# A change to a kernel

A Trainium2 kernel in raw Bass. Each change is traced through the code before it is run; then its result is given, and at the end why.

## The inputs

From the reference program:

~~~python
D_MODEL = 1024
BATCH = 1
SEQ = 512
DEPTH = 2
DEC_BATCH = 8
DEC_SEQ = 1
PAST_LEN = 4096
PAGE_SIZE = 128
N_EVEN = (DEPTH + 1) // 2
N_ODD = DEPTH // 2
D_A = D_MODEL // 2
D_B = D_MODEL // 2
N_HEADS = 8
HEAD_DIM = D_A // N_HEADS
N_KV_HEADS = 2
Q_PER_KV = N_HEADS // N_KV_HEADS
IDX_HEADS = 8
IDX_DIM = 64
TOPK_MAX = 256
Q_BLOCK = 128
N_BUCKETS = 32
REL_MAX_EXACT = N_BUCKETS // 2
REL_MAX_DIST = 128
RG_BLOCKS = 8
RG_BLOCK = D_B // RG_BLOCKS
RG_CONV = 4
RG_C = 8.0
D_C = D_MODEL
CHUNK = 128
C_GROUPS = 8
C_GROUP_DIM = D_C // C_GROUPS
D_FF = 256 * ((8 * D_MODEL // 3 + 255) // 256)
FFN_CONV = 3
EPS = 1e-6
AB_SPLITS = (N_HEADS * HEAD_DIM, N_KV_HEADS * HEAD_DIM, N_KV_HEADS * HEAD_DIM,
             IDX_HEADS * IDX_DIM, IDX_DIM, IDX_HEADS, D_B, D_B)
P_AB = sum(AB_SPLITS)
kernel_name = 'hybrid_dsa_rglru_gmlp_step'
~~~

The reference program's inputs, by name, type and shape:

~~~text
x_prompt: float32 [1, 512, 1024]
x_sample: float32 [8, 1, 1024]
cache_k: float32 [1, 320, 128, 2, 64]
cache_v: float32 [1, 320, 128, 2, 64]
cache_idx_k: float32 [1, 320, 128, 64]
state_rglru_h: float32 [1, 8, 512]
state_rglru_conv: float32 [1, 8, 3, 512]
state_ffn_conv: float32 [2, 8, 2, 2816]
page_table: int32 [8, 32]
norm_mix: float32 [2, 1024]
norm_ffn: float32 [2, 1024]
norm_final: float32 [1024]
rel_bias: float32 [32, 8]
w_in_ab: float32 [1, 1024, 2376]
w_out_ab: float32 [1, 1024, 1024]
rg_conv_w: float32 [1, 4, 512]
rg_conv_b: float32 [1, 512]
rg_wa: float32 [1, 8, 64, 64]
rg_ba: float32 [1, 512]
rg_wx: float32 [1, 8, 64, 64]
rg_bx: float32 [1, 512]
rg_lambda: float32 [1, 512]
w_in_c: float32 [1, 1024, 2048]
b_in_c: float32 [1, 2048]
sgu_norm: float32 [1, 1024]
sgu_w: float32 [1, 8, 128, 128]
sgu_b: float32 [1, 8, 128]
w_out_c: float32 [1, 1024, 1024]
ffn_w_up: float32 [2, 1024, 5632]
ffn_conv_w: float32 [2, 3, 2816]
ffn_conv_b: float32 [2, 2816]
ffn_w_down: float32 [2, 2816, 1024]
~~~

## The kernel

This version passes the check below. Parts that the changes do not touch are left out, as marked.

~~~python
import math
from contextlib import ExitStack
import numpy as np
import concourse.bass as bass
from concourse import mybir
ACT = mybir.ActivationFunctionType
ALU = mybir.AluOpType
AX = mybir.AxisListType
F32 = mybir.dt.float32
F32R = mybir.dt.float32r
BF16 = mybir.dt.bfloat16
I32 = mybir.dt.int32
P = 128
D = 1024
KT_D = D // P
SEQ, DEC = 512, 8
T = SEQ + DEC
HT = T // 2
EPS = 1e-6
D_FF = 2816
NF = D_FF // P
# ... lines 22 to 24 left out
S0, G0 = {}, {}
_s = _g = 0
for _n, _groups, _per in STAGES:
    S0[_n], G0[_n] = _s, _g
# ... lines 29 to 39 left out
GW = 2 + SEQ + 3 * DEC
def vec_columns():
    at, out = 0, {}
# ... lines 43 to 51 left out
        self.eng, self.sem, self.base, self.n = eng, sem, 0, 0
# ... lines 53 to 63 left out
def build_step(nc, ins, outs):
# ... lines 65 to 67 left out
    with ExitStack() as ctx:
        sem = lambda name: ctx.enter_context(nc.semaphore(name))
        base = 16512
        limit = nc.sbuf_usable_end
        def at(name, shape, dt, offset):
            size = int(np.prod(shape[1:])) * (2 if dt == BF16 else 4)
            assert offset % 32 == 0 and offset + size <= limit, (name, offset, size, limit)
            return nc.alloc_sbuf_tensor_at(name, shape, dt, offset=offset)
# ... lines 76 to 80 left out
        o_tmp = o_h + 2 * NF * T * 4
        o_const = o_tmp + 16640
        res = at("res", [P, KT_D, T], F32, o_res)
        xh = at("xh", [P, KT_D, T], F32R, o_xn)
        xl = at("xl", [P, KT_D, T], F32R, o_xn + KT_D * T * 4)
        w_raw = [at(f"w_raw{i}", [P, 8, 256], F32, o_raw + i * SLAB * 4) for i in range(2)]
        w_h = [at(f"w_h{i}", [P, 8, 256], F32R, o_whl + i * SLAB * 4) for i in range(2)]
        w_l = [at(f"w_l{i}", [P, 8, 256], F32R, o_whl + (2 + i) * SLAB * 4) for i in range(2)]
        hh = at("hh", [P, NF, T], F32R, o_h)
# ... lines 90 to 102 stand in the diff
        o_st = o_const + 1024 + (NVEC * 4 + 31) // 32 * 32
        st = at("st", [P, NF, DEC, 2], F32, o_st)
        ost = at("ost", [P, NF, 2 + 2 * DEC], F32, o_st + 1408)
# ... lines 106 to 108 left out
        qt = at("qt", [P, 4, T], F32, o); o += 8320
        o_qi = o
        qit = at("qit", [P, 4, T], F32, o); o += 8320
        relu_b = [at(f"relu{i}", [P, SEQ], F32, o + 2048 * i) for i in range(3)]
        sw = at("sw", [P, NT, 8], F32, o + 6144); o += 8192
        kid = at("kid", [P, T], F32, o); o += 2080
        kt = at("kt", [P, T], F32, o); o += 2080
        vt = at("vt", [P, T], F32, o); o += 2080
        o_wi = o
        wit = at("wit", [8, T], F32, o); o += 2080
# ... lines 119 to 121 left out
        gg = at("gg", [P, 4, T], F32, o); o += 8320
# ... lines 123 to 151 left out
        before = at("before", [P, P], F32, o); o += 512
# ... lines 153 to 188 left out
        vtc = at("vtc", [P, KT_D, T], F32, o); o += 16640
        ut = at("ut", [P, KT_D, T], F32, o); o += 16640
# ... lines 191 to 196 left out
        yt = at("yt", [P, KT_D, T], F32, o_h)
        ps = ctx.enter_context(nc.psum_tensor("ps", [P, 8, 512], F32))
# ... lines 199 to 207 stand in the diff
        d_x, d_c, d_vec, d_tab, d_scr, d_f0, d_sgu = (sem("d_x"), sem("d_c"), sem("d_vec"), sem("d_tab"),
                                                      sem("d_scr"), sem("d_f0"), sem("d_sgu"))
# ... lines 210 to 220 left out
        gelu_b = sem("gelu_b")
# ... lines 222 to 245 left out
        ats_done = sem("ats_done")
        vtr, vev, mix_mm, z_done, wm_done = sem("vtr"), sem("vev"), sem("mix_mm"), sem("z_done"), sem("wm_done")
# ... lines 248 to 254 stand in the diff
        def grp(parity, tile):
            return ps[:, 4 * parity + 2 * tile:4 * parity + 2 * tile + 2, 0:HT]
        def head_of(m):
            return m // 2 + 4 * (m % 2)
        FILL = {"in_ab": 0, "out_ab": 1, "up0": 2, "in_c": 3, "out_c": 4, "up1": 5}
# ... lines 260 to 269 left out
        def _(sp):
            sp.dma_start(res[:], x_t).then_inc(d_x, 16)
            sp.dma_start(vecs[:], vec).then_inc(d_vec, 16)
            sp.dma_start(st[:], ffn0[0]).then_inc(d_st, 16)
            def load(s, slot, n=8):
                sp.dma_start(w_raw[slot][:, 0:n, :],
                             wstream[s, :, 0:n * 256].rearrange("p (k c) -> p k c", c=256)).then_inc(landed[slot], 16)
            for s in range(10):
                if s >= 2:
# ... lines 279 to 286 stand in the diff
            sp.wait_ge(hst_done, 1)
            sp.dma_start(h_o, hst[:]).then_inc(d_out, 16)
            sp.dma_start(c_o, cst[:]).then_inc(d_out, 16)
            sp.wait_ge(pv_mm, DEC - 1)
            for s in (10, 11):
                load(s, s % 2)
            def load_loop(first, n):
                with sp.Fori(0, n // 2) as i:
                    for r in range(2):
                        s = first + r + i * 2
                        sp.wait_ge(w_hi, s - 1)
                        sp.wait_ge(w_lo, s - 1)
# ... lines 299 to 325 left out
        def _(act):
            ch = Chain(act, astep)
            for dst, src, s in ((ident, c_ident, d_c), (relt, rel, d_tab), (dist, c_dist, d_tab),
                                (flip, c_flip, d_tab), (sdist, c_sdist, d_tab), (pt, pages, d_pt),
                                (bits, c_bits, d_pt), (h0s, h0, d_rgs)):
                act.dma_start(dst[:], src).then_inc(s, 16)
            def split(s, slot, n=8):
                act.wait_ge(landed[slot], 16 * (s // 2 + 1) if isinstance(s, int) else s)
                act.activation(w_h[slot][:, 0:n, :], w_raw[slot][:, 0:n, :], ACT.Copy).then_inc(w_hi, 1)
            def squares(n, g, done):
                return act.activation((acc if g == 0 else sq)[:], res[:, 2 * g:2 * g + 2, :], ACT.Square).then_inc(done, 1)
# ... lines 337 to 343 stand in the diff
                act.activation(xh[:, k, :], source, ACT.Copy).then_inc(x_hi, 1)
            act.wait_ge(d_x, 16)
            for g in range(4):
                if g >= 2:
                    act.wait_ge(acc_done, g - 1)
# ... lines 349 to 351 left out
            for k in range(KT_D):
                fill_high(0, k, xn[k % 3][:], xn_done, k + 1)
            def evac_ab(g):
# ... lines 355 to 377 stand in the diff
                ch.link(act.activation(fneg[:, 0:512], ps[0:8, 4, :], ACT.Copy, scale=-1.0))
                ch.link(act.activation(fneg[:, 512:640], ps[0:8, 5, 0:128], ACT.Copy, scale=-1.0))
                act.dma_start(scratch.ap(), fneg[:]).then_inc(d_scr, 16)
                act.wait_ge(sb_mm, 1)
                act.activation(sbias[:].rearrange("p t h -> p (t h)"), ps[:, 6, 0:NT * 8], ACT.Copy,
                               scale=-1.0).then_inc(sb_ev, 1)
                act.wait_ge(d_scr, 16)
                act.dma_start(tabf[:], bass.AP(scratch.ap().tensor, 0, [[1, P], [640, 8], [1, SEQ]])).then_inc(d_scr, 16)
            def table(m):
                act.wait_ge(tab_mm, m + 1)
                act.activation(tab[:, m, :], ps[:, 4 + m % 2, :], ACT.Copy).then_inc(tab_ev, 1)
            def relu(i):
                nk = P * (i // 8 + 2)
# ... lines 391 to 394 left out
            def evac_unit(u):
                act.wait_ge(tr_done, u + 1)
                if u < NUNITS_I:
                    if u >= 4:
                        act.wait_ge(sc_unit, u - 3)
                    dst, src = ikt[u % 4], ps[:, 4 + u % 2, :]
                else:
# ... lines 402 to 404 left out
                    dst, src = kts[v % 8], ps[:, u % 4, :]
# ... lines 406 to 461 left out
            for i in range(32):
                nk = P * (i // 8 + 1)
# ... lines 464 to 466 left out
                act.activation(pr[i % 2][:, 0:nk], lg[i % 2][:, 0:nk], ACT.Exp, scale=-1.0,
                               bias=nmin[:, i % 2:i % 2 + 1],
# ... lines 469 to 481 left out
            act.activation(atr[:, :, 3 * P:4 * P], ps[:, 5, :].rearrange("p (j c) -> p j c", j=4),
                           ACT.Copy).then_inc(at_ev, 1)
# ... lines 484 to 490 left out
            for k in range(4):
                fill_high(1, 4 + k, atr[:, k, :], ats_done, 2)
            def split_next(s, n=8):
# ... lines 494 to 531 stand in the diff
                name = f"down{layer}"
                for q in range(12):
# ... lines 534 to 547 stand in the diff
            down_stage(0, 2)
            act.dma_start(wm[:], sgu_w).then_inc(d_sgu, 16)
# ... lines 550 to 568 stand in the diff
                if g == 5:
                    norm_root(3)
            for k in range(KT_D):
                act.wait_ge(vtr, k + 1)
                act.activation(vnat[:, k, :], ps[:, k % 4, :], ACT.Copy).then_inc(vev, 1)
                if k >= 1:
                    fill_high(4, k - 1, zz[(k - 1) % 2][:], z_done, k)
# ... lines 576 to 594 stand in the diff
                        out = [ps[:, 4 * parity + 2 * t + h, 0:HT] for h in range(2)]
                        hi = [xhi[:, k0 + k, h * HT:(h + 1) * HT] for h in range(2)]
                        lo = [xlo[:, k0 + k, h * HT:(h + 1) * HT] for h in range(2)]
                        for h in range(2):
                            pe.matmul(out[h], wh, hi[h], start=(first and k == 0), stop=False)
                            pe.matmul(out[h], wh, lo[h], start=False, stop=False)
                        for h in range(2):
# ... lines 602 to 609 stand in the diff
                for h in range(2):
                    for t in range(2):
                        ins = pe.matmul(stat_ps(n)[:, h, :], ones[:], acc[:, t, h * HT:(h + 1) * HT],
                                        start=(t == 0), stop=(t == 1))
                ins.then_inc(stat_mm, 1)
            pe.wait_ge(setup_v, 2)
            stats(0, (acc_done, 3))
            def bias_products():
                pe.wait_ge(d_tab, 64)
                pe.wait_ge(d_c, 16)
                pe.wait_ge(rms_done, 1)
# ... lines 621 to 636 left out
            def index_product(i):
# ... lines 638 to 645 stand in the diff
                    pe.wait_ge(relu_done, i - 3)
                pe.matmul(ps[:, 4 + i % 4, 0:P * (blk + 1)], qit[rows_, h // 2, blk * P:(blk + 1) * P],
                          kid[rows_, 0:P * (blk + 1)], start=True, stop=True).then_inc(idx_mm, 1)
# ... lines 649 to 704 left out
            for g in range(10):
                slot = g % 2
# ... lines 707 to 713 stand in the diff
                        wh = w_h[slot][:, k, t * P:(t + 1) * P]
                        wl = w_l[slot][:, k, t * P:(t + 1) * P]
# ... lines 716 to 719 left out
                        for h in range(2):
                            ins = pe.matmul(ps[:, 2 * t + h, 0:HT], wl, xh[:, k, h * HT:(h + 1) * HT], start=False,
                                            stop=(k == 7))
# ... lines 723 to 730 stand in the diff
            for n in range(8):
# ... lines 732 to 841 left out
            pe.wait_ge(pv_ev, DEC)
# ... lines 843 to 864 stand in the diff
                        q = r % 3
                        if q == 0:
# ... lines 867 to 887 stand in the diff
                    pe.wait_ge(vnorm, k + 1)
# ... lines 889 to 893 left out
                if k >= 1:
# ... lines 895 to 898 left out
                    for n in range(NCH):
                        ins = pe.matmul(ps[:, 4 + j % 4, n * P:(n + 1) * P], vnat[:, j, n * P:(n + 1) * P], wm[:, j, :],
# ... lines 901 to 909 stand in the diff
            tt, ts, stt = dve.tensor_tensor, dve.tensor_scalar, dve.scalar_tensor_tensor
            def split(s, slot, n=8):
# ... lines 912 to 914 left out
            def add_squares(n, g, ready, value):
                dve.wait_ge(ready, value)
                if g >= 2:
                    dve.wait_ge(acc_done, 3 * n + g - 1)
# ... lines 919 to 925 stand in the diff
                for k in range(KT_D):
                    if k >= 3:
                        dve.wait_ge(x_lo, 8 * fill + k - 2)
                    stt(xn[k % 3][:], res[:, k, :], col(gains[0], gains[1] + k), rstd[:], ALU.mult, ALU.mult)\
                        .then_inc(xn_done, 1)
# ... lines 931 to 938 left out
            ts(rows[:], pt[:], 4.0, col("row_mod4", 0), ALU.mult, ALU.add).then_inc(rows_done, 1)
            def evac_ab(g):
# ... lines 941 to 961 stand in the diff
                    if q % 16 == 0:
# ... lines 963 to 966 left out
                    if q % 16 == 15:
                        ts(pick[blk][:], pick[blk][:], -3.2e38, BIG, ALU.is_ge, ALU.mult).then_inc(topk_done, 1)
            def accumulate(i):
# ... lines 970 to 973 left out
                if h == 0:
                    ts(pick[blk][:], r, w, None, ALU.mult).then_inc(score_acc, 1)
                else:
                    dve.wait_ge(score_acc, i)
                    stt(pick[blk][:], r, w, pick[blk][:], ALU.mult, ALU.add).then_inc(score_acc, 1)
            def sample_operands():
# ... lines 980 to 985 left out
                tt(mrow[0:8, :].rearrange("p (b h) -> p b h", h=8),
# ... lines 987 to 994 stand in the diff
                ins.then_inc(q_ready, 1)
            def decay_constants():
                L = [lamt[:, n, :] for n in range(8)]
                lam = vecs[:, VC["rg_lam"]:VC["rg_lam"] + 4]
                stt(L[0], lam, -1.0, lam, ALU.mult, ALU.max).then_inc(sp_z, 1)
                dve.wait_ge(sp_e, 1)
                ts(L[2], L[1], 1.0, None, ALU.add).then_inc(sp_z, 1)
# ... lines 1002 to 1009 left out
                ch.link(ts(L[5], lam, -1.0, 0.0, ALU.mult, ALU.max))
                ch.link(tt(L[4], L[4], L[5], ALU.add))
# ... lines 1012 to 1019 stand in the diff
                    for tap in range(4):
                        w = col("rg_w", 4 * tap + j)
                        for part in range(2):
                            dst = xc[:, j, 0:SEQ] if part == 0 else xc[:, j, SEQ:T]
# ... lines 1024 to 1041 left out
            for g in range(10):
# ... lines 1043 to 1063 left out
                for half in range(2):
# ... lines 1065 to 1067 left out
                    for b in range(DEC):
                        if sample_scored(b) == 2 * g + half:
                            last = score(b)
                evac_ab(g)
                if g >= 4:
                    topk_rounds(q, rounds[g][2])
# ... lines 1074 to 1080 stand in the diff
            def logits_in(b):
                dve.wait_ge(sl_mm, b + 1)
                tt(sl[:, b, :, :], ps[:, 4 + b % 2, 0:NT * 8].rearrange("p (t h) -> p t h", h=8), sbias[:],
                   ALU.add).then_inc(sl_done, 1)
# ... lines 1085 to 1087 left out
            def rg_share(j):
# ... lines 1089 to 1091 left out
                stt(th[:, j, :], th[:, j, :], 2.0, q1[:, j, :], ALU.mult, ALU.mult).then_inc(e_done, 1)
# ... lines 1093 to 1131 left out
            def p_logits(i):
                nk = P * (i // 8 + 1)
# ... lines 1134 to 1139 left out
            def p_turned(i):
                nk = P * (i // 8 + 1)
# ... lines 1142 to 1208 left out
            def add_group(name, g):
                dve.wait_ge(slab_done, S0[name] + (g + 1) * (3 if name[:4] == "down" else 1))
                for t in range(2):
# ... lines 1212 to 1229 stand in the diff
                with dve.Fori(0, NF // 2) as i:
                    ch.enter(i, 4)
                    for r in range(2):
# ... lines 1233 to 1239 stand in the diff
                        n = GW - 2
                        ch.link(ts(t1[:], gbuf[r][:, 0:n], w[0], bias, ALU.mult, ALU.add))
# ... lines 1242 to 1284 stand in the diff
                    dve.wait_ge(x_lo, 32 + k - 1)
                ts(z[:, SEQ:T], vtc[:, k, SEQ:T], sw0[:, k:k + 1], sb0[:, k:k + 1], ALU.mult, ALU.add)
                dve.wait_ge(mix_mm, k + 1)
                ch.link(tt(z[:, 0:SEQ].rearrange("p (n t) -> p n t", n=NCH),
# ... lines 1289 to 1299 stand in the diff
        def _(pool):
            def fill_low(fill, k, source, ready, value):
                pool.wait_ge(x_hi, 8 * fill + k + 1)
                pool.tensor_tensor(xl[:, k, :], source, xh[:, k, :].bitcast(F32), ALU.subtract).then_inc(x_lo, 1)
# ... lines 1304 to 1330 left out
            pool.memset(wax[:], 0.0).then_inc(wax0, 1)
# ... lines 1332 to 1339 stand in the diff
            for j in range(4):
# ... lines 1341 to 1344 left out
            pool.wait_ge(slab_done, 10)
# ... lines 1346 to 1376 left out
            for i in range(32):
# ... lines 1378 to 1380 left out
                pool.tensor_tensor(bm[i % 2][:, 0:P * (blk + 1)], tab[:, m, SEQ - P - P * blk:SEQ], pick[blk][:],
                                   ALU.add).then_inc(bm_done, 1)
# ... lines 1383 to 1385 left out
                    gather(vg, cache_v, b, s_v)
# ... lines 1387 to 1395 stand in the diff
                    pool.wait_ge(d_f0, 16)
                for r in range(2):
                    pool.memset(gbuf[r][:, 0:2], 0.0).then_inc(gbuf_free, 1)
                with pool.Fori(0, NF // 2) as i:
                    for r in range(2):
                        g = G0[f"up{layer}"] + r + i * 2
                        f = layer * NF + r + i * 2
                        trip = gbuf[r][:, 2 + SEQ:].rearrange("p (b c) -> p b c", c=3)
# ... lines 1404 to 1410 stand in the diff
                        pool.tensor_copy(ost[:, bass.ds(r + i * 2, 1), 2:].rearrange("p a (b c) -> p (a b) c", c=2),
# ... lines 1412 to 1426 stand in the diff
    def bucket(n):
# ... lines 1428 to 1436 left out
    before = np.triu(np.ones((P, P), np.float32), 1)
# ... lines 1438 to 1440 left out
def kernel(**a):
# ... lines 1442 to 1444 left out
    def tiles(w):
# ... lines 1446 to 1460 left out
    def up(w):
# ... lines 1462 to 1467 left out
    ident, flip, before, dist, sdist, bits, mod4 = shape_constants()
# ... lines 1469 to 1492 left out
    arrays, ins, outs = {}, [], []
# ... lines 1494 to 1511 left out
~~~

## The check

Each version is built for the chip and then run in the instruction-level simulator with its race detector on. The run must end, and the outputs must be finite and agree with the reference within bounds. A version can fail by a data race, a semaphore race, a deadlock, NaN or inf, wrong values, a read of memory that it has not written, or a refusal by the build. The simulator fills memory that was never written with NaN and refuses most reads of bytes that still belong to an earlier tile. The race detector takes semaphore waits and drains, with what follows from them, as order. Queue order serves between TensorE's matmuls and transposes, except in the row-tile case below; on another engine it does not order a compute instruction's write after an earlier compute instruction's read, whatever the distance. It also counts as data races, when nothing orders them, two engines on one PSUM bank and 32-partition quadrant, reads included; two matmuls from different row tiles of one tiling mode into one bank and quadrant; and two Pool instructions in which different Q7 cores both read or both write the same 16 partitions, the cores being counted from each operand's start partition. A wait on an engine's compute instruction covers its earlier compute instructions. Most reads of SBUF or PSUM bytes last written under another tensor's name are refused, padding included.

## Change 1, to the kernel above

~~~diff
--- before.py
+++ after.py
@@ -90,13 +90,12 @@
         hl = at("hl", [P, NF, T], F32R, o_h + NF * T * 4)
         sq = at("sq", [P, 2, T], F32, o_tmp)
         acc = at("acc", [P, 2, T], F32, o_tmp + 4160)
-        rstd = at("rstd", [P, T], F32, o_tmp + 8320)
-        xn = [at(f"xn{i}", [P, T], F32, o_tmp + 10400 + 2080 * i) for i in range(3)]
+        xn = [at(f"xn{i}", [P, T], F32, o_tmp + 8320 + 2080 * i) for i in range(3)]
+        rstd = at("rstd", [P, T], F32, o_tmp + 14560)
         gbuf = [at(f"gbuf{i}", [P, GW], F32, o_tmp + 2176 * i) for i in range(2)]
         t1 = at("t1", [P, GW - 2], F32, o_tmp + 4352)
         t2 = at("t2", [P, GW - 2], F32, o_tmp + 6528)
-        gel = at("gel", [P, GW - 2], F32, o_tmp + 8704)
-        hf = [at(f"hf{i}", [P, T], F32, o_tmp + 10880 + 2080 * i) for i in range(2)]
+        hf = [at(f"hf{i}", [P, T], F32, o_tmp + 8704 + 2080 * i) for i in range(2)]
         ident = at("ident", [P, P], F32, o_const)
         ones = at("ones", [P, P], F32, o_const + 512)
         vecs = at("vecs", [P, NVEC], F32, o_const + 1024)
@@ -199,9 +198,10 @@
         scratch = nc.dram_tensor("bias_by_distance", (8, 640), F32)
         landed = [sem(f"slab_landed{i}") for i in range(2)]
         w_hi, w_lo, slab_done = sem("w_hi"), sem("w_lo"), sem("slab_done")
-        act_free, dve_free = sem("act_free"), sem("dve_free")
+        a_free, b_free = sem("a_free"), sem("b_free")
         xn_done, x_hi, x_lo = sem("xn_done"), sem("x_hi"), sem("x_lo")
         h_hi, h_lo = sem("h_hi"), sem("h_lo")
+        h_ready = sem("h_ready")
         conv_done, gel_done, st_in, gbuf_free = sem("conv_done"), sem("gel_done"), sem("st_in"), sem("gbuf_free")
         sq_done, acc_done, stat_mm, rms_done, rstd_done = (sem("sq_done"), sem("acc_done"), sem("stat_mm"),
                                                            sem("rms_done"), sem("rstd_done"))
@@ -248,7 +248,10 @@
         vnorm = sem("vnorm")
         y_done = sem("y_done")
         def stat_ps(n):
-            return ps[:, 6:8, 0:HT] if n == 0 else ps[:, 0:2, 0:HT]
+            b = {0: 6, 3: 0, 5: 0}.get(n, 4)
+            return ps[:, b:b + 2, 0:HT]
+        def norm_tile(n):
+            return xn[0] if n == 3 else rstd
         block = ctx.enter_context(nc.Block())
         col = lambda name, n: vecs[:, VC[name] + n:VC[name] + n + 1]
         halves = lambda a: a.rearrange("p (h c) -> p h c", h=2)
@@ -279,8 +282,8 @@
                     sp.wait_ge(w_hi, s - 1)
                     sp.wait_ge(w_lo, s - 1)
                 load(s, s % 2)
-            sp.wait_ge(act_free, 4)
-            sp.wait_ge(dve_free, 4)
+            sp.wait_ge(a_free, 4)
+            sp.wait_ge(b_free, 4)
             sp.dma_start(k_o, kt[:]).then_inc(d_out, 16)
             sp.dma_start(v_o, vt[:]).then_inc(d_out, 16)
             sp.dma_start(ki_o, kid[0:64, :]).then_inc(d_out, 16)
@@ -337,7 +340,7 @@
             def norm_root(n):
                 act.wait_ge(stat_mm, n + 1)
                 act.wait_ge(setup_v, 2)
-                return act.activation(halves(rstd[:]), stat_ps(n), ACT.Sqrt, scale=1.0 / D,
+                return act.activation(halves(norm_tile(n)[:]), stat_ps(n), ACT.Sqrt, scale=1.0 / D,
                                       bias=epsc[:]).then_inc(rms_done, 1)
             def fill_high(fill, k, source, ready, value):
                 act.wait_ge(ready, value)
@@ -355,23 +358,23 @@
                 act.wait_ge(half_done, g + 1)
                 a = grp(0, 0)
                 if g == 0:
-                    act.activation(halves(kid[:]), a, ACT.Copy).then_inc(act_free, 1)
+                    act.activation(halves(kid[:]), a, ACT.Copy).then_inc(a_free, 1)
                 elif g in (1, 2):
-                    act.activation(halves(qit[:, 2 * g - 2, :]), a, ACT.Copy).then_inc(act_free, 1)
+                    act.activation(halves(qit[:, 2 * g - 2, :]), a, ACT.Copy).then_inc(a_free, 1)
                 elif g == 3:
-                    act.activation(halves(vt[:]), a, ACT.Copy).then_inc(act_free, 1)
+                    act.activation(halves(vt[:]), a, ACT.Copy).then_inc(a_free, 1)
                 elif g in (4, 5):
-                    act.activation(halves(qt[:, 2 * g - 8, :]), a, ACT.Copy, scale=-0.125).then_inc(act_free, 1)
+                    act.activation(halves(qt[:, 2 * g - 8, :]), a, ACT.Copy, scale=-0.125).then_inc(a_free, 1)
                 elif g in (6, 7):
                     j = 2 * g - 12
                     act.activation(xr[:, j, 3:3 + HT], a[:, 0, :], ACT.Copy)
                     act.activation(xr[:, j, 3 + HT:3 + SEQ], a[:, 1, 0:SEQ - HT], ACT.Copy)
                     act.activation(xr[:, j, 3 + SEQ:].rearrange("p (b c) -> p b c", c=4)[:, :, 3],
-                                   a[:, 1, SEQ - HT:HT], ACT.Copy).then_inc(act_free, 1)
+                                   a[:, 1, SEQ - HT:HT], ACT.Copy).then_inc(a_free, 1)
                 else:
-                    act.activation(halves(gg[:, 2 * g - 16, :]), a, ACT.Gelu_apprx_tanh).then_inc(act_free, 1)
+                    act.activation(halves(gg[:, 2 * g - 16, :]), a, ACT.Gelu_apprx_tanh).then_inc(a_free, 1)
             def gelu_of(g):
-                act.wait_ge(dve_free, g + 1)
+                act.wait_ge(b_free, g + 1)
                 act.activation(gg[:, 2 * g - 15, :], gg[:, 2 * g - 15, :], ACT.Gelu_apprx_tanh).then_inc(gelu_b, 1)
             def bias_tables():
                 act.wait_ge(f_mm, 1)
@@ -494,38 +497,36 @@
                 if s + 2 < NSLABS:
                     act.wait_ge(slab_done, s + 1)
                     split(s + 2, s % 2, n)
-            def out_stage(name, norm):
-                for g in range(4):
-                    if g < 3:
-                        split_next(S0[name] + g)
-                    act.wait_ge(dve_free, G0[name] + g + 1)
-                    if g >= 2:
-                        act.wait_ge(acc_done, 3 * norm + g - 1)
-                    squares(norm, g, act_free)
+            def fill_scaled(norm, fill, tiles):
+                for k in tiles:
+                    fill_high(fill, k, xn[k % 3][:], xn_done, 8 * (norm if norm < 3 else norm - 1) + k + 1)
+            def group_squares(name, norm, g):
+                act.wait_ge(b_free, G0[name] + g + 1)
+                if g >= 2:
+                    act.wait_ge(acc_done, 3 * norm + g - 1)
+                squares(norm, g, a_free)
+            def out_stage(name, norm, fill):
+                for g in range(3):
+                    split_next(S0[name] + g)
+                    group_squares(name, norm, g)
+                act.wait_ge(slab_done, S0[name] + 4)
+                fill_scaled(norm, fill, (0, 1))
+                group_squares(name, norm, 3)
+                fill_scaled(norm, fill, range(2, KT_D))
                 split_next(S0[name] + 3)
-            def norm_fill(norm, fill):
                 norm_root(norm)
-                for k in range(KT_D):
-                    fill_high(fill, k, xn[k % 3][:], xn_done, 8 * (norm if norm < 3 else norm - 1) + k + 1)
             def up_stage(layer):
                 name = f"up{layer}"
                 with act.Fori(0, NF // 2) as i:
                     for r in range(2):
                         s = S0[name] + r + i * 2
-                        g = G0[name] + r + i * 2
                         f = layer * NF + r + i * 2
                         act.wait_ge(slab_done, s + 1)
-                        act.wait_ge(gbuf_free, f + 1 + 2 * layer)
-                        a = grp(r, 0)
-                        act.activation(gbuf[r][:, 2:2 + HT], a[:, 0, :], ACT.Copy)
-                        act.activation(gbuf[r][:, 2 + HT:2 + SEQ], a[:, 1, 0:SEQ - HT], ACT.Copy)
-                        act.activation(gbuf[r][:, 2 + SEQ:].rearrange("p (b c) -> p b c", c=3)[:, :, 2],
-                                       a[:, 1, SEQ - HT:HT], ACT.Copy).then_inc(act_free, 1)
                         act.wait_ge(landed[r], 16 * ((S0[name] + 2) // 2 + 1) + i * 16)
                         act.activation(w_h[r][:], w_raw[r][:], ACT.Copy).then_inc(w_hi, 1)
                         act.wait_ge(conv_done, f + 1)
-                        act.activation(gel[:], t1[:], ACT.Gelu_apprx_tanh).then_inc(gel_done, 1)
-                        act.wait_ge(dve_free, g + 1)
+                        act.activation(t1[:], t1[:], ACT.Gelu_apprx_tanh).then_inc(gel_done, 1)
+                        act.wait_ge(h_ready, f + 1)
                         act.activation(hh[:, bass.ds(i * 2 + r, 1), :].rearrange("p a t -> p (a t)"), hf[r][:],
                                        ACT.Copy).then_inc(h_hi, 1)
             def down_stage(layer, norm):
@@ -534,14 +535,12 @@
                     if q < 11:
                         split_next(S0[name] + q, 6 if q % 3 == 0 else 8)
                     if q % 3 == 2:
-                        g = q // 3
-                        act.wait_ge(dve_free, G0[name] + g + 1)
-                        if g >= 2:
-                            act.wait_ge(acc_done, 3 * norm + g - 1)
-                        squares(norm, g, act_free)
+                        group_squares(name, norm, q // 3)
+                        if layer == 0:
+                            fill_scaled(norm, FILL["in_c"], (2 * (q // 3), 2 * (q // 3) + 1))
                 split_next(S0[name] + 11)
-            out_stage("out_ab", 1)
-            norm_fill(1, 2)
+                norm_root(norm)
+            out_stage("out_ab", 1, FILL["up0"])
             act.wait_ge(d_out, 16 * 5)
             act.wait_ge(at_tr, 4)
             up_stage(0)
@@ -550,19 +549,20 @@
             act.dma_start(sb_b[:], sgu_b).then_inc(d_sgu, 16)
             act.dma_start(sw0[:], sgu_w0).then_inc(d_sgu, 16)
             act.dma_start(sb0[:], sgu_b0).then_inc(d_sgu, 16)
-            norm_fill(2, 3)
             for g in range(8):
-                act.wait_ge(slab_done, S0["in_c"] + g + 1)
+                if g < 7:
+                    split_next(S0["in_c"] + g)
                 dst, j = (vtc, 2 * g) if g < 4 else (ut, 2 * g - 8)
                 bcol = (8 + j) if g < 4 else j
-                act.activation(halves(dst[:, j, :]), grp(g % 2, 0), ACT.Gelu_apprx_tanh,
-                               bias=col("b_in", bcol)).then_inc(act_free, 1)
-                split_next(S0["in_c"] + g)
-                act.wait_ge(dve_free, G0["in_c"] + g + 1)
-                act.activation(dst[:, j + 1, :], dst[:, j + 1, :], ACT.Gelu_apprx_tanh).then_inc(gelu_b, 1)
+                act.wait_ge(a_free, G0["in_c"] + g + 1)
+                act.activation(dst[:, j, :], dst[:, j, :], ACT.Gelu_apprx_tanh, bias=col("b_in", bcol)).then_inc(gelu_b, 1)
+                act.wait_ge(b_free, G0["in_c"] + g + 1)
+                act.activation(dst[:, j + 1, :], dst[:, j + 1, :], ACT.Gelu_apprx_tanh,
+                               bias=col("b_in", bcol + 1)).then_inc(gelu_b, 1)
+                if g == 7:
+                    split_next(S0["in_c"] + g)
                 if g < 4:
-                    act.wait_ge(gelu_b, 2 + g + 1)
-                    act.wait_ge(act_free, G0["in_c"] + g + 1)
+                    act.wait_ge(gelu_b, 2 + 2 * g + 2)
                     if g >= 2:
                         act.wait_ge(acc_done, 3 * 3 + g - 1)
                     act.activation((acc if g == 0 else sq)[:], vtc[:, 2 * g:2 * g + 2, :], ACT.Square).then_inc(sq_done, 1)
@@ -576,19 +576,19 @@
             fill_high(4, 7, zz[1][:], z_done, 8)
             act.wait_ge(vnorm, 8)
             act.dma_start(cv_o, vtc[:, :, SEQ:T]).then_inc(d_out, 16)
-            out_stage("out_c", 4)
-            norm_fill(4, 5)
+            out_stage("out_c", 4, FILL["up1"])
             act.wait_ge(d_out, 16 * 6)
             up_stage(1)
             down_stage(1, 5)
-            norm_root(5)
         @block.tensor
         def _(pe):
-            def use_slab(slot, parity, s, first, last, xhi, xlo, k0=0, nk=8, x_wait=None):
+            def use_slab(slot, parity, s, first, last, xhi, xlo, k0=0, nk=8, x_wait=None, middle=None):
                 pe.wait_ge(w_lo, s + 1)
                 for k in range(nk):
                     if x_wait is not None:
                         pe.wait_ge(x_wait[0], x_wait[1] + k0 + k + 1)
+                    if middle is not None and k == 4:
+                        middle()
                     for t in range(2):
                         wh = w_h[slot][:, k, t * P:(t + 1) * P]
                         wl = w_l[slot][:, k, t * P:(t + 1) * P]
@@ -602,8 +602,8 @@
                             ins = pe.matmul(out[h], wl, hi[h], start=False, stop=(last and k == nk - 1))
                 ins.then_inc(slab_done, 1)
             def free(g):
-                pe.wait_ge(act_free, g - 1)
-                pe.wait_ge(dve_free, g - 1)
+                pe.wait_ge(a_free, g - 1)
+                pe.wait_ge(b_free, g - 1)
             def stats(n, *waits):
                 for s_, v_ in waits:
                     pe.wait_ge(s_, v_)
@@ -638,8 +638,8 @@
                 blk, h = i // 8 + 1, i % 8
                 rows_ = slice(64 * (h % 2), 64 * (h % 2) + 64)
                 if i == 0:
-                    pe.wait_ge(act_free, 3)
-                    pe.wait_ge(dve_free, 3)
+                    pe.wait_ge(a_free, 3)
+                    pe.wait_ge(b_free, 3)
                 if i == 3:
                     pe.wait_ge(wi_nat, 1)
                 if i >= 4:
@@ -707,7 +707,7 @@
                 pe.wait_ge(w_lo, g + 1)
                 for t in range(2):
                     if g >= 1:
-                        pe.wait_ge(act_free if t == 0 else dve_free, g)
+                        pe.wait_ge(a_free if t == 0 else b_free, g)
                     for k in range(8):
                         if g == 0:
                             pe.wait_ge(x_lo, k + 1)
@@ -723,8 +723,8 @@
                         if k == 7:
                             ins.then_inc(half_done if t == 0 else slab_done, 1)
                         beside(g, 8 * t + k)
-            pe.wait_ge(act_free, 10)
-            pe.wait_ge(dve_free, 10)
+            pe.wait_ge(a_free, 10)
+            pe.wait_ge(b_free, 10)
             pe.wait_ge(d_wax, 64)
             pe.wait_ge(sc_free, 8)
             pe.wait_ge(ev_a, NUNITS_I)
@@ -843,22 +843,28 @@
             for b in range(DEC):
                 ins = pe.transpose(ps[:, 7, 2 * P + 8 * b:2 * P + 8 * b + 8], pvs[:, b, :], ident[0:8, 0:8])
             ins.then_inc(pv_tr, 1)
-            def out_stage(name, fill, norm):
+            def first_slabs(name, norm):
+                g = G0[name]
+                free(g)
+                use_slab(0, 0, S0[name], True, True, xh, xl, x_wait=(x_lo, 8 * FILL[name]),
+                         middle=lambda: stats(norm, (acc_done, 3 * norm + 3), (a_free, g), (b_free, g)))
+                free(g + 1)
+                pe.wait_ge(rms_done, norm + 1)
+                use_slab(1, 1, S0[name] + 1, True, True, xh, xl)
+            def out_stage(name):
                 with pe.Fori(0, 2) as i:
-                    for r in range(2):
-                        g = G0[name] + r + i * 2
-                        free(g)
-                        use_slab(r, r, S0[name] + r + i * 2, True, True, xh, xl,
-                                 x_wait=(x_lo, 8 * fill) if r == 0 else None)
-                stats(norm, (acc_done, 3 * norm + 3))
-            def up_stage(layer):
-                name = f"up{layer}"
-                with pe.Fori(0, NF // 2) as i:
                     for r in range(2):
                         free(G0[name] + r + i * 2)
                         use_slab(r, r, S0[name] + r + i * 2, True, True, xh, xl,
                                  x_wait=(x_lo, 8 * FILL[name]) if r == 0 else None)
-            def down_stage(layer, norm):
+            def up_stage(layer, norm):
+                name = f"up{layer}"
+                first_slabs(name, norm)
+                with pe.Fori(0, NF // 2 - 1) as i:
+                    for r in range(2):
+                        free(G0[name] + 2 + r + i * 2)
+                        use_slab(r, r, S0[name] + 2 + r + i * 2, True, True, xh, xl)
+            def down_stage(layer):
                 name = f"down{layer}"
                 with pe.Fori(0, 2) as i:
                     for r in range(6):
@@ -867,21 +873,20 @@
                             free(G0[name] + r // 3 + i * 2)
                         use_slab(r % 2, r // 3, S0[name] + r + i * 6, q == 0, q == 2, hh, hl,
                                  k0=8 * q, nk=6 if q == 2 else 8, x_wait=(h_lo, NF * layer) if r < 3 else None)
-                stats(norm, (acc_done, 3 * norm + 3))
-            out_stage("out_ab", 1, 1)
-            up_stage(0)
-            down_stage(0, 2)
-            for first in (0, 4, 6):
+            out_stage("out_ab")
+            up_stage(0, 1)
+            down_stage(0)
+            first_slabs("in_c", 2)
+            for first in (2, 6):
                 if first == 6:
-                    stats(3, (acc_done, 12), (act_free, G0["in_c"] + 5), (dve_free, G0["in_c"] + 5))
+                    stats(3, (acc_done, 12), (gelu_b, 10), (a_free, G0["in_c"] + 5), (b_free, G0["in_c"] + 5))
                     pe.wait_ge(rms_done, 4)
-                with pe.Fori(0, 2 if first == 0 else 1) as i:
+                with pe.Fori(0, 2 if first == 2 else 1) as i:
                     for r in range(2):
                         free(G0["in_c"] + first + r + i * 2)
-                        use_slab(r, r, S0["in_c"] + first + r + i * 2, True, True, xh, xl,
-                                 x_wait=(x_lo, 8 * FILL["in_c"]) if first == 0 and r == 0 else None)
-            pe.wait_ge(act_free, G0["out_c"])
-            pe.wait_ge(dve_free, G0["out_c"])
+                        use_slab(r, r, S0["in_c"] + first + r + i * 2, True, True, xh, xl)
+            pe.wait_ge(a_free, G0["out_c"])
+            pe.wait_ge(b_free, G0["out_c"])
             pe.wait_ge(wm_done, 1)
             for k in range(KT_D + 1):
                 if k < KT_D:
@@ -901,9 +906,10 @@
                                         start=True, stop=True)
                     ins.then_inc(mix_mm, 1)
             pe.wait_ge(z_done, 8)
-            out_stage("out_c", 4, 4)
-            up_stage(1)
-            down_stage(1, 5)
+            out_stage("out_c")
+            up_stage(1, 4)
+            down_stage(1)
+            stats(5, (acc_done, 18))
         @block.vector
         def _(dve):
             ch = Chain(dve, vstep)
@@ -919,7 +925,7 @@
                 tt(acc[:], acc[:], sq[:], ALU.add).then_inc(acc_done, 1)
             def norm_scale(n):
                 dve.wait_ge(rms_done, n + 1)
-                dve.reciprocal(rstd[:], rstd[:]).then_inc(rstd_done, 1)
+                dve.reciprocal(norm_tile(n)[:], norm_tile(n)[:]).then_inc(rstd_done, 1)
                 dve.wait_ge(rstd_done, n + 1)
             def norm_fill(n, fill, gains, count):
                 norm_scale(n)
@@ -941,21 +947,21 @@
                 dve.wait_ge(slab_done, g + 1)
                 b = grp(0, 1)
                 if g == 0:
-                    ts(halves(wit[:]), b[0:8], DEC ** -0.5 * 0.125, None, ALU.mult).then_inc(dve_free, 1)
+                    ts(halves(wit[:]), b[0:8], DEC ** -0.5 * 0.125, None, ALU.mult).then_inc(b_free, 1)
                 elif g in (1, 2):
-                    dve.tensor_copy(halves(qit[:, 2 * g - 1, :]), b).then_inc(dve_free, 1)
+                    dve.tensor_copy(halves(qit[:, 2 * g - 1, :]), b).then_inc(b_free, 1)
                 elif g == 3:
-                    dve.tensor_copy(halves(kt[:]), b).then_inc(dve_free, 1)
+                    dve.tensor_copy(halves(kt[:]), b).then_inc(b_free, 1)
                 elif g in (4, 5):
-                    ts(halves(qt[:, 2 * g - 7, :]), b, -0.125, None, ALU.mult).then_inc(dve_free, 1)
+                    ts(halves(qt[:, 2 * g - 7, :]), b, -0.125, None, ALU.mult).then_inc(b_free, 1)
                 elif g in (6, 7):
                     j = 2 * g - 11
                     dve.tensor_copy(xr[:, j, 3:3 + HT], b[:, 0, :])
                     dve.tensor_copy(xr[:, j, 3 + HT:3 + SEQ], b[:, 1, 0:SEQ - HT])
                     dve.tensor_copy(xr[:, j, 3 + SEQ:].rearrange("p (b c) -> p b c", c=4)[:, :, 3],
-                                    b[:, 1, SEQ - HT:HT]).then_inc(dve_free, 1)
+                                    b[:, 1, SEQ - HT:HT]).then_inc(b_free, 1)
                 else:
-                    dve.tensor_copy(halves(gg[:, 2 * g - 15, :]), b).then_inc(dve_free, 1)
+                    dve.tensor_copy(halves(gg[:, 2 * g - 15, :]), b).then_inc(b_free, 1)
             def topk_rounds(first, n):
                 for q in range(first, first + n):
                     blk = q // 16 + 1
@@ -987,8 +993,8 @@
                    ident[0:8, 0:8].rearrange("p (a h) -> p a h", a=1).broadcast_to((8, DEC, 8)),
                    wit[0:8, SEQ:T].rearrange("p (b a) -> p b a", a=1).broadcast_to((8, DEC, 8)), ALU.mult).then_inc(wib_rhs, 1)
             def attention_queries():
-                dve.wait_ge(act_free, 6)
-                dve.wait_ge(dve_free, 6)
+                dve.wait_ge(a_free, 6)
+                dve.wait_ge(b_free, 6)
                 for h in range(2):
                     ins = dve.tensor_copy(qbd[64 * h:64 * h + 64, :, 4 * h:4 * h + 4],
                                           qt[64 * h:64 * h + 64, :, SEQ:T].rearrange("p j b -> p b j"))
@@ -1012,8 +1018,8 @@
                 ts(L[6], L[4], 8.0, None, ALU.mult)
                 ts(L[7], L[4], -8.0, None, ALU.mult).then_inc(sp_c, 1)
             def convolution():
-                dve.wait_ge(act_free, 8)
-                dve.wait_ge(dve_free, 8)
+                dve.wait_ge(a_free, 8)
+                dve.wait_ge(b_free, 8)
                 dve.wait_ge(xr_st, 1)
                 quads = xr[:, :, 3 + SEQ:].rearrange("p j (b c) -> p j b c", c=4)
                 for j in range(4):
@@ -1074,7 +1080,7 @@
                     q += rounds[g][2]
             last.then_inc(sc_all, 1)
             dve.wait_ge(sc_all, 2)
-            dve.wait_ge(act_free, 10)
+            dve.wait_ge(a_free, 10)
             dve.memset(onesb[:], 1.0)
             ch.link(dve.memset(cand[:], 0))
             bc = lambda a: a.rearrange("p (b a) -> p b a", a=1).broadcast_to((P, DEC, NT))
@@ -1212,18 +1218,32 @@
                     for h in range(2):
                         r = res[:, 2 * g + t, h * HT:(h + 1) * HT]
                         ins = tt(r, ps[:, 4 * (g % 2) + 2 * t + h, 0:HT], r, ALU.add)
-                ins.then_inc(dve_free, 1)
+                ins.then_inc(b_free, 1)
             def split_next(s, n=8):
                 if s + 2 < NSLABS:
                     split(s + 2, s % 2, n)
-            def out_stage(name, norm):
+            def scaled(norm, fill, gains, tiles):
+                for k in tiles:
+                    if k >= 3:
+                        dve.wait_ge(x_lo, 8 * fill + k - 2)
+                    ts(xn[k % 3][:], res[:, k, :], col(gains[0], gains[1] + k), None, ALU.mult).then_inc(xn_done, 1)
+            def out_stage(name, norm, fill, gains):
                 for g in range(4):
                     add_group(name, g)
                     if g < 3:
                         split_next(S0[name] + g)
+                    if g == 1:
+                        dve.wait_ge(b_free, G0[name] + 2)
+                        dve.wait_ge(x_lo, 8 * fill)
+                        scaled(norm, fill, gains, (0, 1, 2))
+                    if g == 3:
+                        dve.wait_ge(b_free, G0[name] + 4)
+                        scaled(norm, fill, gains, (3,))
                     if g >= 1:
-                        add_squares(norm, g, act_free, G0[name] + g + 1)
+                        add_squares(norm, g, a_free, G0[name] + g + 1)
+                scaled(norm, fill, gains, range(4, KT_D))
                 split_next(S0[name] + 3)
+                norm_scale(norm)
             def up_stage(layer):
                 name = f"up{layer}"
                 dve.wait_ge(d_st, 16 * (layer + 1))
@@ -1233,7 +1253,15 @@
                         s = S0[name] + r + i * 2
                         g = G0[name] + r + i * 2
                         f = layer * NF + r + i * 2
-                        dve.wait_ge(act_free, g + 1)
+                        dve.wait_ge(slab_done, s + 1)
+                        dve.wait_ge(gbuf_free, f + 2 + 2 * layer)
+                        a, u = grp(r, 0), grp(r, 1)
+                        tt(gbuf[r][:, 2:2 + HT], a[:, 0, :], rstd[:, 0:HT], ALU.mult)
+                        tt(gbuf[r][:, 2 + HT:2 + SEQ], a[:, 1, 0:SEQ - HT], rstd[:, HT:SEQ], ALU.mult)
+                        tt(gbuf[r][:, 2 + SEQ:].rearrange("p (b c) -> p b c", c=3)[:, :, 2],
+                           a[:, 1, SEQ - HT:HT], rstd[:, SEQ:T], ALU.mult).then_inc(a_free, 1)
+                        tt(halves(hf[r][:]), u, halves(rstd[:]), ALU.mult).then_inc(b_free, 1)
+                        dve.wait_ge(a_free, g + 1)
                         dve.wait_ge(st_in, f + 1)
                         w = [vecs[:, bass.ds(VC["ffn_w"] + (3 * layer + tap) * NF + r + i * 2, 1)] for tap in range(3)]
                         bias = vecs[:, bass.ds(VC["ffn_b"] + layer * NF + r + i * 2, 1)]
@@ -1242,43 +1270,45 @@
                         ch.link(stt(t2[:], gbuf[r][:, 1:n + 1], w[1], t1[:], ALU.mult, ALU.add))
                         stt(t1[:], gbuf[r][:, 2:n + 2], w[2], t2[:], ALU.mult, ALU.add).then_inc(conv_done, 1)
                         split(s + 2, r)
+                        dve.wait_ge(b_free, g + 1)
                         dve.wait_ge(gel_done, f + 1)
-                        u = grp(r, 1)
-                        tt(hf[r][:, 0:HT], u[:, 0, :], gel[:, 0:HT], ALU.mult)
-                        tt(hf[r][:, HT:SEQ], u[:, 1, 0:SEQ - HT], gel[:, HT:SEQ], ALU.mult)
-                        tt(hf[r][:, SEQ:T], u[:, 1, SEQ - HT:HT], gel[:, SEQ + 2:n:3], ALU.mult).then_inc(dve_free, 1)
+                        tt(hf[r][:, 0:SEQ], hf[r][:, 0:SEQ], t1[:, 0:SEQ], ALU.mult)
+                        tt(hf[r][:, SEQ:T], hf[r][:, SEQ:T], t1[:, SEQ + 2:n:3], ALU.mult).then_inc(h_ready, 1)
                     ch.leave(NF // 2)
             def down_stage(layer, norm):
                 name = f"down{layer}"
                 for q in range(12):
+                    g = q // 3
                     if q % 3 == 2:
-                        add_group(name, q // 3)
+                        add_group(name, g)
                     if q < 11:
                         split_next(S0[name] + q, 6 if q % 3 == 0 else 8)
-                    if q % 3 == 2 and q > 2:
-                        add_squares(norm, q // 3, act_free, G0[name] + q // 3 + 1)
+                    if q % 3 == 2 and layer == 0:
+                        dve.wait_ge(b_free, G0[name] + g + 1)
+                        scaled(norm, FILL["in_c"], ("norm_mix", 8), (2 * g, 2 * g + 1))
+                    if q % 3 == 2 and g >= 1:
+                        add_squares(norm, g, a_free, G0[name] + g + 1)
                 split_next(S0[name] + 11)
-            out_stage("out_ab", 1)
-            norm_fill(1, 2, ("norm_ffn", 0), 1)
+                norm_scale(norm)
+            out_stage("out_ab", 1, FILL["up0"], ("norm_ffn", 0))
             up_stage(0)
             down_stage(0, 2)
-            norm_fill(2, 3, ("norm_mix", 8), 2)
             for g in range(8):
                 dve.wait_ge(slab_done, S0["in_c"] + g + 1)
-                dst, j = (vtc, 2 * g + 1) if g < 4 else (ut, 2 * g - 7)
-                ts(halves(dst[:, j, :]), grp(g % 2, 1), col("b_in", (8 if g < 4 else 0) + j), None, ALU.add)\
-                    .then_inc(dve_free, 1)
+                dst, j = (vtc, 2 * g) if g < 4 else (ut, 2 * g - 8)
+                tt(halves(dst[:, j, :]), grp(g % 2, 0), halves(rstd[:]), ALU.mult).then_inc(a_free, 1)
+                tt(halves(dst[:, j + 1, :]), grp(g % 2, 1), halves(rstd[:]), ALU.mult).then_inc(b_free, 1)
                 split_next(S0["in_c"] + g)
                 if 1 <= g < 4:
                     add_squares(3, g, sq_done, 4 + g + 1)
                 if g == 5:
                     norm_scale(3)
-                    dve.wait_ge(gelu_b, 2 + 4)
+                    dve.wait_ge(gelu_b, 2 + 8)
                     for k in range(KT_D):
-                        stt(vtc[:, k, :], vtc[:, k, :], col("sgu_norm", k), rstd[:], ALU.mult, ALU.mult).then_inc(vnorm, 1)
+                        stt(vtc[:, k, :], vtc[:, k, :], col("sgu_norm", k), norm_tile(3)[:], ALU.mult, ALU.mult).then_inc(vnorm, 1)
             dve.wait_ge(vnorm, 8)
             dve.wait_ge(d_sgu, 64)
-            dve.wait_ge(gelu_b, 2 + 8)
+            dve.wait_ge(gelu_b, 2 + 16)
             for k in range(KT_D):
                 z = zz[k % 2]
                 if k >= 2:
@@ -1289,11 +1319,9 @@
                            ps[:, 4 + k % 4, :].rearrange("p (n t) -> p n t", n=NCH),
                            sb_b[:, k:k + 1, :].broadcast_to((P, NCH, P)), ALU.add))
                 tt(z[:], z[:], ut[:, k, :], ALU.mult).then_inc(z_done, 1)
-            out_stage("out_c", 4)
-            norm_fill(4, 5, ("norm_ffn", 8), 3)
+            out_stage("out_c", 4, FILL["up1"], ("norm_ffn", 8))
             up_stage(1)
             down_stage(1, 5)
-            norm_scale(5)
             for k in range(KT_D):
                 stt(yt[:, k, :], res[:, k, :], col("norm_final", k), rstd[:], ALU.mult, ALU.mult).then_inc(y_done, 1)
         @block.gpsimd
@@ -1332,8 +1360,8 @@
             for b in range(2, 7):
                 pool.wait_ge(tr_done, 4 * (b - 1))
                 gather(ik, cache_i, b, s_ik)
-            pool.wait_ge(act_free, 8)
-            pool.wait_ge(dve_free, 8)
+            pool.wait_ge(a_free, 8)
+            pool.wait_ge(b_free, 8)
             pool.wait_ge(d_rgc, 64)
             pool.tensor_copy(cst[:, :, 0:3], xr[:, :, SEQ:SEQ + 3])
             quads = xr[:, :, 3 + SEQ:].rearrange("p j (b c) -> p j b c", c=4)
@@ -1387,9 +1415,10 @@
             pool.wait_ge(rg_done, 4)
             for k in range(8):
                 fill_low(1, k, gg[:, k, :] if k < 4 else atr[:, k - 4, :], None, 0)
-            def up_stage(layer, fill):
+            def up_stage(layer, fill, norm):
                 for k in range(KT_D):
                     fill_low(fill, k, xn[k % 3][:], None, 0)
+                pool.wait_ge(stat_mm, norm + 1)
                 pool.wait_ge(d_st, 16 * (layer + 1))
                 pool.wait_ge(d_out, 16 * 5)
                 if layer == 1:
@@ -1404,7 +1433,7 @@
                         one = lambda t, w: t[:, bass.ds(r + i * 2, 1), :].rearrange("p a c -> p (a c)")
                         pool.tensor_copy(trip[:, :, 0:2], st[:, bass.ds(r + i * 2, 1), :, :].rearrange("p a b c -> p (a b) c"))\
                             .then_inc(st_in, 1)
-                        pool.wait_ge(act_free, g + 1)
+                        pool.wait_ge(a_free, g + 1)
                         pool.wait_ge(st_in, f + 1)
                         pool.tensor_copy(ost[:, bass.ds(r + i * 2, 1), 0:2].rearrange("p a c -> p (a c)"),
                                          gbuf[r][:, SEQ:SEQ + 2])
@@ -1412,15 +1441,15 @@
                                          trip[:, :, 1:3]).then_inc(gbuf_free, 1)
                         pool.wait_ge(h_hi, f + 1)
                         pool.tensor_tensor(one(hl, T), hf[r][:], one(hh, T).bitcast(F32), ALU.subtract).then_inc(h_lo, 1)
-            up_stage(0, 2)
+            up_stage(0, FILL["up0"], 1)
+            for k in range(KT_D):
+                fill_low(3, k, xn[k % 3][:], None, 0)
             pool.wait_ge(d_sgu, 64)
             pool.affine_select(out=wm[:], in_=wm[:], compare_op=ALU.is_ge, fill=0.0, base=0,
                                pattern=[[0, KT_D], [1, P]], channel_multiplier=-1).then_inc(wm_done, 1)
             for k in range(KT_D):
-                fill_low(3, k, xn[k % 3][:], None, 0)
-            for k in range(KT_D):
                 fill_low(4, k, zz[k % 2][:], None, 0)
-            up_stage(1, 5)
+            up_stage(1, FILL["up1"], 4)
 _OUT = [("y", (P, KT_D, T)), ("k", (P, T)), ("v", (P, T)), ("ki", (64, T)), ("h", (P, 4, 1 + DEC)),
         ("c", (P, 4, 27)), ("cv", (P, KT_D, DEC)), ("f", (2, P, NF, 2 + 2 * DEC))]
 def shape_constants():
~~~

### Trace

1. Hunks in order, facts only.
- Tiles: `xn` moves to o_tmp+8320..14560, `rstd` to 14560..16640; `gel` goes; `hf` at 8704 and 10784.
- Semaphores: `act_free`/`dve_free` become `a_free`/`b_free`; `h_ready` is new.
- `stat_ps`: n=0 banks 6,7; n=3,5 banks 0,1; others 4,5. `norm_tile(3)` is `xn[0]`.
- Scalar: `fill_scaled`, `group_squares`; gate copies leave `up_stage`; gelu on `t1` in place; `in_c` gelu in place.
- Tensor: `first_slabs` puts the statistics inside slab 0 at k=4; the loops start at slab 2.
- Vector: `scaled` multiplies by the gain only; `rstd` multiplies the products in up and `in_c`.
- Pool: `stat_mm` wait, `fill_low(3, ...)` before the `d_sgu` wait.

2. Space. GW = 538. gbuf0 is 0..2152, gbuf1 2176..4328, t1 4352..6496, t2 6528..8672, hf0 8704..10784, hf1 10784..12864. All lie inside the 16640 bytes, and `rstd` is now touched by none of them, which it needs because it is read throughout up. Overlaps: gbuf with sq/acc, t1 and t2 with acc, t2 and hf0 with xn0, the hf pair with xn1 and xn2.

3. Does Pool write `gbuf` while sq/acc are still read? Fills now precede the statistics, so x_hi no longer orders this. `pool.wait_ge(stat_mm, norm + 1)` does: the matmul waited on `acc_done`, which follows the DVE reads of sq.

4. Up loop, f=0 (g=14): DVE waits slab_done 15 and gbuf_free 2, the two memsets. f=1 waits 3, Pool's release of f=0. f=2 waits 4. The last, f=21, waits 23 = 2+21. Layer 1's f=22 waits 26 = 24+2. Pool's release precedes its `h_hi` wait and needs only a_free and st_in, so no cycle forms.

5. `hf[r]` at f overwrites what Pool read at f-2 in `hl`. The release of f-1 follows that instruction on Pool, and a wait covers earlier ones, so f+2 rather than f+1 closes it. ScalarE's read at f-2 precedes h_hi, which Pool awaited.

6. Is single `t1` overwritten by the next trip's `ts(t1...)` while the closing product still reads it? DVE queue order would not serve. Between them stands `dve.wait_ge(a_free, g + 1)`, met by a later DVE instruction of the new trip, so it covers the reads, and t2's as well. `gbuf[r]` rewritten at f against conv reads at f-2: `gel_done` f-1 follows `conv_done` f-1.
`b_free, g + 1` orders the hf write before its reuse; `h_ready` is on the second product and covers the first. Chain links stay four per trip.

7. Shapes and operands. a[:,1,0:252] pairs with gbuf 262..514 and rstd 260..512; the decode part is 8 against rstd 512..520. `t1[:, 514:536:3]` has 8 elements. Each product by `rstd` in the up loop takes one PSUM input and one SBUF input, legal on VectorE.

8. out_ab (S0=10, G0=10, fill 2). Could `xh` be overwritten while out slabs read it? ScalarE waits slab_done 14 before `fill_scaled(norm, fill, (0, 1))`; `xl` follows x_hi. Could `xn` be overwritten early? DVE waits x_lo 16 before k=0,1,2, and later tiles wait x_lo 16+k-2. `res` tiles 0..2 are written by groups 0 and 1, awaited by b_free 12; tile 3 after b_free 14 is later than needed.

9. Cycle check there. ScalarE g=2 needs acc_done 3*1+1 from DVE g=1; then slab 13; fills 0,1 with xn_done 9,10; then squares 3 needing b_free 14 and acc_done 5, given by DVE g=2. DVE g=3 posts b_free 14, waits x_lo 17 from fill 0, then a_free 14. All earlier steps suffice. Tiles 4..7 wait x_lo 18..21, the first fed by ScalarE's fill 1, the others by its range(2,8). The slab 15 split follows, then `norm_root`.

10. first_slabs up0: slab 14 was split at g=2. At k=4 the statistics need acc_done 6, a_free 14, b_free 14, none of which needs slab 14. They write banks 4,5, whose old group 3 was read by b_free 14. Slab 0 accumulates in banks 0..3, so `start` clears no bits there: the Trainium skill's PSUM page gives the zero region as one bank. Slab 15 writes banks 4..7 only after `rms_done` 2, the Sqrt's read.

11. Mixed increments on `a_free`: ScalarE posts 14; DVE posts 15 after slab_done 15, after PE awaited 14. ScalarE's 37 follows b_free 37, later than DVE's 36. DVE's 41 follows PE's wait for 40; ScalarE's 49 follows b_free 49. Each handover is ordered. `b_free` has DVE alone.

12. down0: `xn` overlays hf and t2. The first `scaled` follows slab_done of slab 2, for which PE awaited h_lo 22; DVE's own reads are covered by its b_free wait. Tiles 2g,2g+1 need x_lo from fills at most 2g-2, made a group earlier. Pool reaches `fill_low(3)` straight after `up_stage(0)`; the sgu DMAs start after down0, and the moved wait on them therefore does not close a cycle. Gain index norm_mix 8, xn_done 16+k+1: right. For norm 4 it is 24+k+1.

13. in_c: gelu_b is 2 at entry and 18 at the end; waits 2+2g+2, 10 and 18 fit. Statistics 3 write banks 0,1 after a_free/b_free G0+5, freeing group 4; group 6 waits rms_done 4. `xn[0]` as the norm tile: its last fill-3 readers precede x_lo 32, which PE awaited in slab 0. `rstd` survives for groups 6 and 7. At g=5 both engines post slab-7 splits before waiting on the norm.

14. out_c, up1, down1: x_lo 40 precedes overwriting `xn`, and DVE's reads of `xn[0]` are covered by b_free. Statistics 5 need acc_done 18, after which banks 0,1 are read out; ScalarE's Sqrt and DVE's `norm_scale(5)` follow. The math is unchanged because the per-token factor commutes with each matmul; biases are added inside gelu after it. The places of `zz` and of attention tiles are left out.

15. No fault is found. The riskiest access is the rewriting of `hf[r]` and `t1` by later trips, closed by `gbuf_free, f + 2 + 2 * layer` and `a_free, g + 1`. A pass is forecast, with residual doubt over unseen aliases of the moved offsets.

Verdict before the run: it passes the check (chance of passing: 82 in 100).

### Result

The version passed the check.

## Why change 1 passed

A near version deadlocked:

~~~text
DeadlockException: Deadlock detected!
simulate(): machine quiescent with 27 timeline(s) still parked — deadlock:
  core 0 I-1198: parked on SemWait { wait: SyncWait { sync_type: semaphore, id: 107, ant_name: Some("xn_done"), wait_mode: sem_ge_imm, wait_value: Some(20), wait_reg: None }, receive_overhead_ns: 8 }
  core 0 I-298: parked on SemWait { wait: SyncWait { sync_type: semaphore, id: 102, ant_name: Some("w_hi"), wait_mode: sem_ge_reg, wait_value: None, wait_reg: Some("SP_tmp_290") }, receive_overhead_ns: 0 }
[cut]
~~~

From that version to this one:

~~~diff
--- before.py
+++ after.py
@@ -1443,9 +1443,9 @@
                         pool.tensor_tensor(one(hl, T), hf[r][:], one(hh, T).bitcast(F32), ALU.subtract).then_inc(h_lo, 1)
             up_stage(0, FILL["up0"], 1)
+            for k in range(KT_D):
+                fill_low(3, k, xn[k % 3][:], None, 0)
             pool.wait_ge(d_sgu, 64)
             pool.affine_select(out=wm[:], in_=wm[:], compare_op=ALU.is_ge, fill=0.0, base=0,
                                pattern=[[0, KT_D], [1, P]], channel_multiplier=-1).then_inc(wm_done, 1)
-            for k in range(KT_D):
-                fill_low(3, k, xn[k % 3][:], None, 0)
             for k in range(KT_D):
                 fill_low(4, k, zz[k % 2][:], None, 0)
~~~

The easiest place to break was Pool's order after `up_stage(0, FILL["up0"], 1)`. `down_stage(0, 2)` now scales and fills tiles while it runs, so Pool's `fill_low(3, ...)` must proceed during that stage. This version puts that loop ahead of `pool.wait_ge(d_sgu, 64)`.

The near version had the wait first. In `down_stage`, DVE's `scaled` writes tiles 0 to 2, raising `xn_done` to 19. Tile 3 waits for `x_lo` 8*3 + 3 - 2 = 25, which Pool's first `fill_low(3, ...)` would post. Pool waits for `d_sgu`, but ScalarE starts those DMAs only after `down_stage(0, 2)`. ScalarE is inside it, waiting for `xn_done` 16 + 3 + 1 = 20. That closes the cycle.

The message shows I-1198 parked on `xn_done` with wait value 20. It prints no engine, so ScalarE is likely. The `w_hi` waiter I-298 is likely SP, stalled because ScalarE stopped splitting slabs.

In the kernel before the change the same Pool order stood. There `act.dma_start(wm[:], sgu_w)` and the other `d_sgu` loads preceded `norm_fill(2, 3)`, so the wait could be met. The deciding rule is that Pool takes its waits and its work in program order, so a wait must not precede the work that its own producer needs.

On a chip. No chip run of this version is shown, and a pass in the simulator leaves that open.

The trace in hindsight. The forecast was right. Step 12 decided it: it saw that Pool reaches `fill_low(3)` directly, that the sgu DMAs start after down0, and that the moved wait closes no cycle. The near run confirms that reading. Step 15 instead ranked the reuse of `hf[r]` and `t1` as the riskiest; the pass settles that doubt for the simulator only.

Step 14 left the places of `zz` and the attention tiles open because their lines are left out; the pass shows no refusal or race there. The trace named no fault.

To carry over. When per-tile fills move into an earlier stage, check that the engine consuming them does not first wait on a DMA that another engine starts only after that stage, and count the producer's tile-reuse wait to find where it would stall.
